# A change to a kernel

A Trainium2 kernel in Tile. Each change is traced through the code before it is run; then its result is given, and at the end why.

## The inputs

From the reference program:

~~~python
D_MODEL = 1024
BATCH = 1
SEQ = 512
DEPTH = 2
CHUNK = 64
SGU_GROUPS = 4
SGU_GROUP_DIM = 64
SGU_WIDTH = SGU_GROUPS * SGU_GROUP_DIM
SGU_BLOCK = 128
RET_HEADS = 4
RET_KDIM = 64
RET_VDIM = 64
POOL_WINDOWS = (2, 4, 8, 16)
POOL_GROUP_DIM = 64
POOL_WIDTH = 4 * POOL_GROUP_DIM
MLA_HEADS = 4
MLA_Q_RANK = 256
MLA_KV_RANK = 128
MLA_NOPE_DIM = 64
MLA_ROPE_DIM = 32
MLA_V_DIM = 64
Q_BLOCK = 128
ROPE_BASE = 10000.0
N_BRANCH = 4
BRANCH_WIDTH = 256
D_FF = 2816
PLE_DIM = 256
ALPHA = (2 * DEPTH) ** 0.25
BETA = (8 * DEPTH) ** -0.25
LN_EPS = 1e-5
RMS_EPS = 1e-6
GN_EPS = 1e-5
IN_SIZES = (SGU_WIDTH, SGU_WIDTH,
            RET_HEADS * RET_KDIM, RET_HEADS * RET_KDIM, RET_HEADS * RET_VDIM, RET_HEADS * RET_VDIM,
            POOL_WIDTH,
            MLA_Q_RANK, MLA_KV_RANK, MLA_ROPE_DIM,
            N_BRANCH * D_MODEL)
IN_COLS = sum(IN_SIZES)
kernel_name = 'hybrid_gated_streaming_block'
~~~

The reference program's inputs, by name, type and shape:

~~~text
x: float32 [1, 512, 1024]
p: float32 [2, 1, 512, 256]
positions: int32 [1, 512]
ffn1_up: float32 [2, 1024, 5632]
ffn1_down: float32 [2, 2816, 1024]
ln1_g: float32 [2, 1024]
ln1_b: float32 [2, 1024]
w_in: float32 [2, 1024, 6304]
sgu_ln_g: float32 [2, 256]
sgu_ln_b: float32 [2, 256]
sgu_w: float32 [2, 4, 128, 128]
sgu_b: float32 [2, 4, 128]
pool_w: float32 [2, 4, 64, 64]
pool_scale: float32 [2, 256]
mla_q_norm: float32 [2, 256]
mla_kv_norm: float32 [2, 128]
mla_w_uq: float32 [2, 256, 384]
mla_w_ukv: float32 [2, 128, 512]
w_branch: float32 [2, 4, 256, 1024]
w_out: float32 [2, 1024, 1024]
ln2_g: float32 [2, 1024]
ln2_b: float32 [2, 1024]
ffn2_up: float32 [2, 1024, 5632]
ffn2_down: float32 [2, 2816, 1024]
w_ple_gate: float32 [2, 1024, 1024]
w_ple: float32 [2, 256, 1024]
ln3_g: float32 [2, 1024]
ln3_b: float32 [2, 1024]
~~~

## The kernel

This version passes the check below. Parts that the changes do not touch are left out, as marked.

~~~python
import math
from contextlib import ExitStack
import numpy as np
import concourse.bass as bass
import concourse.tile as tile
from concourse import mybir
F32 = mybir.dt.float32
F32R = mybir.dt.float32r
I32 = mybir.dt.int32
AF = mybir.ActivationFunctionType
ALU = mybir.AluOpType
AX = mybir.AxisListType
PSUM = bass.MemoryType.PSUM
DRAM = bass.MemoryType.DRAM
P = 128
D = 1024
KD = D // P
SEQ = 512
NT = SEQ // P
DEPTH = 2
NFF = 22
ALPHA2 = 2.0 * float(np.float32((2 * DEPTH) ** 0.25))
CHUNKS = ((0, 6), (6, 12), (12, 18), (18, 22))
HT = SEQ // 2
HK = KD // 2
# ... lines 26 to 31 stand in the diff
        self.gen, self.ready, self.done = gen, 0.0, False
class Weave:
    def __init__(self):
        self.now, self.chains, self.depth = 0.0, [], 0
    def tick(self, us):
        self.now += us
        if self.depth == 0:
            for c in list(self.chains):
                if not c.done and c.ready <= self.now:
                    self.step(c)
    def step(self, c):
        self.depth += 1
        try:
            wait = next(c.gen)
            c.ready = self.now + wait
        except StopIteration:
            c.done = True
            self.chains.remove(c)
        self.depth -= 1
    def spawn(self, gen):
        c = Chain(gen)
        self.chains.append(c)
        self.step(c)
        return c
    def need(self, *cs):
        for c in cs:
            while not c.done:
                self.now = max(self.now, c.ready)
                self.step(c)
class Trunk:
    def __init__(self, tc, ctx, t):
# ... lines 63 to 65 left out
        self.ring = pool(name="ring", bufs=1)
        self.small = pool(name="small", bufs=4)
# ... lines 68 to 70 left out
        self.qh, self.ql = [c.tile([P, 7, HK, HT], F32R, tag=q, name=q) for q in ("qh", "ql")]
        self.z = [c.tile([P, D], F32, tag=f"z{i}", name=f"z{i}") for i in range(NT)]
# ... lines 73 to 75 left out
        self.more, self.nslot, self.nstage = None, 0, 0
        self.scratch = [self.dram.tile([P, D], F32, tag=f"xs{i}", name=f"xs{i}") for i in range(NT)]
        self.w = Weave()
    def bank(self, name, shape=None):
        return self.psum.tile(shape or [P, 512], F32, tag="b", name=name)
# ... lines 81 to 83 left out
        return [p.tile([P, 1024], F32R, tag=q, name=q, bufs=n) for q in ("whi", "wlo")]
# ... lines 85 to 87 left out
        return p.tile([P, 1024], F32, tag="stage", name="stage", bufs=n)
    def halves(self, src, n):
        h, lo = self.slot()
        self.split(h[:, :n], lo[:, :n], src[:, :n])
        return h, lo
    def weights(self, src, n=1024):
        s = self.stage()
        self.nc.sync.dma_start(out=s[:, :n], in_=src)
        return self.halves(s, n)
    def mm3(self, ps, lh, ll, rh, rl, start, stop, **more):
        mm = self.nc.tensor.matmul
        mm(ps, lh, rl, start=start, stop=False, **more)
        mm(ps, ll, rh, start=False, stop=False, **more)
        mm(ps, lh, rh, start=False, stop=stop, **more)
        self.w.tick(3 * max(ps.free_size() / 2370.0, 0.105))
    def mm(self, ps, l, r, start, stop):
        self.nc.tensor.matmul(ps, l, r, start=start, stop=stop)
# ... lines 105 to 108 left out
    def split(self, hi, lo, src):
        self.nc.scalar.copy(hi, src)
        self.nc.vector.tensor_tensor(lo, src, hi.bitcast(F32), op=ALU.subtract)
# ... lines 112 to 117 left out
        return self.extra.enter_context(self.tc.tile_pool(name="more", bufs=1, reuse_waits="tile"))
    def rstd(self, var, eps, n, name):
        nc = self.nc
        r = self.small.tile([P, n], F32, tag="rs" + name, name="rs" + name)
# ... lines 122 to 124 left out
    def begin(self, up, fp):
        v = self.nc.vector
        ws = [self.slot() for _ in range(4)]
        raw = [self.stage() for q in range(4)]
        ps = [self.bank("up") for _ in range(4)]
        warm = fp.tile([P, 2, SEQ], F32, tag="cc", name="warm", bufs=3)
        self.nc.vector.memset(warm, 0.0)
        warm = warm[:, 0].bitcast(F32R)
        for _ in range(12):
            self.nc.tensor.matmul(ps[3], warm[:, :P], warm, start=True, stop=True)
        xs = [fp.tile([P, HK, SEQ], F32, tag="h", name=f"x0_{q}", bufs=3) for q in range(2)]
        def part(w, q, k):
            c = 512 * (q // 2) + P * (k % HK)
            return w[2 * (q % 2) + k // HK][:, c:c + P]
        for kk in range(KD // 2):
            x = xs[kk // 2][:, 2 * (kk % 2):2 * (kk % 2) + 2, :]
            def weight(q):
                c = 512 * (q // 2) + 256 * (kk % 2)
                n, c = 2 * (q % 2) + kk // 2, slice(c, c + 256)
                self.nc.sync.dma_start(out=raw[n][:, c], in_=up[0][:, n, c])
                self.split(ws[n][0][:, c], ws[n][1][:, c], raw[n][:, c])
            weight(0)
            for j in range(2):
                k = 2 * kk + j
                self.nc.sync.dma_start(out=x[:, j, :], in_=self.t["xT"][:, k, :])
                sl = (slice(None), slice(0, 4, 3) if k < HK else slice(1, 3), k % HK, slice(None))
                self.split(self.qh[sl], self.ql[sl], x[:, j, :].rearrange("p (c n) -> p c n", c=2))
            for q in range(1, 4):
                weight(q)
        for kk in range(KD // 2):
            for q, p in enumerate(ps):
                for k in (2 * kk, 2 * kk + 1):
                    for c in range(2):
                        h, lo = self.x(k, c)
                        self.mm3(p[:, c * HT:(c + 1) * HT], part([w[0] for w in ws], q, k),
                                 part([w[1] for w in ws], q, k), h, lo, k == 0 and c == 0, k == KD - 1,
                                 skip_group_check=True)
        for j in range(0, HK, 2):
            b = [[xs[r][:, j:j + 2, c * HT:(c + 1) * HT] for c in range(2)] for r in range(2)]
            t = self.sums(2)
            v.tensor_tensor(t[0], b[0][0], b[0][1], op=ALU.subtract)
            self.combine(t, b[0][1], b[1][0], b[1][1])
            for c in range(4):
                self.split(self.qh[:, 3 + c, j:j + 2, :], self.ql[:, 3 + c, j:j + 2, :], t[c])
        return ps
    def sums(self, nk):
        a, b = [self.stage().rearrange("p (c k n) -> p c k n", c=2, k=nk) for _ in range(2)]
        return [a[:, 0], b[:, 0], a[:, 1], b[:, 1]]
    def combine(self, t, b12, b21, b22):
        v = self.nc.vector
        v.tensor_tensor(t[2], b22, b12, op=ALU.subtract)
        v.scalar_tensor_tensor(t[1], t[0], -1.0, b22, op0=ALU.mult, op1=ALU.subtract)
        v.scalar_tensor_tensor(t[3], t[1], -1.0, b21, op0=ALU.mult, op1=ALU.subtract)
    def blocks(self, src, n):
        add = lambda o, x, y: self.nc.vector.tensor_tensor(o[:, :n], x[:, :n], y[:, :n], op=ALU.add)
# ... lines 180 to 183 left out
        early = (yield) or self.more is None
        a11 = get(0)
        yield self.halves(a11, n)
        a12 = get(1)
        yield self.halves(a12, n)
# ... lines 189 to 195 left out
        yield self.halves(a11, n)
        yield self.halves(s1, n)
        yield self.halves(a21, n)
# ... lines 199 to 201 left out
        yield self.halves(a12, n)
        yield self.halves(a22, n)
    def unit(self, src, n, tok, c11, c12, c22, early=False):
        nc = self.nc
        v = nc.vector
        sides, wide = (2, n // 4) if tok else (n // 512, HT)
        bank = lambda q: self.bank(q, [P, sides * wide])
        both = lambda ps: ps.rearrange("p (j n) -> p j n", j=sides)
        ws = self.blocks(src, n)
        next(ws)
        where = {"B11": 0, "B21": 1, "B22": 2, "T1": 3, "T2": 4, "T3": 5, "T4": 6}
        def product(ps, b, first, w):
            q = where[b]
            for j in range(sides):
                if tok and q < 2:
                    self.ready(j)
                for k in range(HK):
                    if tok:
                        s, c = slice(j * P, (j + 1) * P), slice(k * wide, (k + 1) * wide)
                        ops = self.qh[:, q, k, s], self.ql[:, q, k, s], w[0][:, c], w[1][:, c]
                    else:
                        c = slice(j * 512 + k * P, j * 512 + (k + 1) * P)
                        ops = w[0][:, c], w[1][:, c], self.qh[:, q, k, :], self.ql[:, q, k, :]
                    self.mm3(ps[:, j * wide:(j + 1) * wide], *ops, first and j == 0 and k == 0, k == HK - 1,
                             skip_group_check=True)
        X, Z = bank("sX"), bank("sZ")
        self.ready(*(range(NT // 2) if not tok else ()))
        product(X, "B11", True, ws.send(early))
        nc.scalar.copy(c11, both(X))
        product(Z, "B21", True, next(ws))
        v.tensor_tensor(c11, both(Z), c11, op=ALU.add)
        yield
        self.ready(*range(NT))
        Y = bank("sY")
        product(X, "T2", False, next(ws))
        nc.scalar.copy(c12, both(X))
        product(Y, "T1", True, next(ws))
        nc.scalar.copy(c22, both(Y))
        product(X, "T3", False, next(ws))
        v.scalar_tensor_tensor(c22, both(X), -1.0, c22, op0=ALU.mult, op1=ALU.subtract)
        product(Y, "B22", False, next(ws))
        v.tensor_tensor(c12, both(Y), c12, op=ALU.add)
        product(X, "T4", False, next(ws))
        yield both(X)
    def tok_unit(self, src, n, raw, early=False):
# ... lines 247 to 249 left out
        yield
        self.nc.scalar.activation(raw[:, 0:2, w:], next(u), AF.Copy, scale=-1.0)
        yield
# ... lines 253 to 256 left out
    def trig(self, scratch):
# ... lines 258 to 261 left out
        two_pi = 2.0 * math.pi
        def parts(v, n, bits):
            out = []
            for _ in range(n):
                m, e = math.frexp(v)
                q = math.trunc(m * 2 ** bits) / 2 ** bits * 2.0 ** e
                out.append(q)
# ... lines 269 to 276 left out
        if scratch is not None:
# ... lines 278 to 288 left out
            def rnd(k, src, scale):
                v.tensor_scalar(k, src, scale, magic, op0=ALU.mult, op1=ALU.add)
# ... lines 291 to 304 left out
            v.tensor_tensor(s, r, e, op=ALU.subtract)
# ... lines 306 to 308 left out
            v.tensor_tensor(r, r, e, op=ALU.subtract)
# ... lines 310 to 320 left out
            v.tensor_scalar(s, s, -1.0, 0.5 * math.pi, op0=ALU.mult, op1=ALU.add)
# ... lines 322 to 325 left out
    def load_gb(self, gb, l, which):
        self.aside(gb[:, 0, :], self.t[f"ln{which}_g"][l].partition_broadcast(P))
        self.aside(gb[:, 1, :], self.t[f"ln{which}_b"][l].partition_broadcast(P))
    def affine(self, gb, i):
        z, pin = self.z[i], self.tc.keep_in_program_order
        pin(self.nc.vector.tensor_tensor(z, z, gb[:, 0, :], op=ALU.mult))
        pin(self.nc.vector.tensor_tensor(z, z, gb[:, 1, :], op=ALU.add))
    def gains(self, l, which):
        gb = self.small.tile([P, 2, KD], F32, tag="gbT", name="gbT", bufs=2)
        self.aside(gb, self.t["lnT"][l, which - 1])
        return gb
    def stats(self, z, i, half):
        if half == 0:
            self.st[i] = self.small.tile([P, 2, 6], F32, tag="st", name="st", bufs=5)
        self.nc.vector.bn_stats(self.st[i][:, half, :], z[:, half * 512:(half + 1) * 512])
    def norm_last(self, z, i, g, b):
        nc = self.nc
        mv = self.small.tile([P, 2], F32, tag="mv", name="mv")
        nc.vector.bn_aggr(mv, self.st[i])
        r = self.rstd(mv[:, 1:2], 4e-5, 1, "ln")
        cols = [slice(j * 512, (j + 1) * 512) for j in range(2)]
        for c in cols:
            nc.vector.scalar_tensor_tensor(z[:, c], z[:, c], mv[:, 0:1], g[:, c], op0=ALU.subtract, op1=ALU.mult)
        for c in cols:
            nc.vector.scalar_tensor_tensor(z[:, c], z[:, c], r[:, 0:1], b[:, c], op0=ALU.mult, op1=ALU.add)
            nc.sync.dma_start(out=self.t["out"][i][:, c], in_=z[:, c])
# ... lines 352 to 365 stand in the diff
            self.split(part(self.qh, q), part(self.ql, q), src)
        yield 6.5
        for j in range(2):
            ps = self.bank("lnT", [P, 4, P])
# ... lines 370 to 380 stand in the diff
        (h11, l11), (h21, l21), (h22, l22), (h12, l12) = [
            (self.qh[:, q].bitcast(F32), self.ql[:, q].bitcast(F32)) for q in range(4)]
        t1, t2, t3, t4 = t
        def put(q, src):
            self.split(self.qh[:, q], self.ql[:, q], src)
        v.tensor_tensor(t1, h11, h12, op=sub)
        v.tensor_tensor(t1, t1, l12, op=sub)
        v.tensor_tensor(t1, t1, l11, op=add)
        v.scalar_tensor_tensor(t2, t1, -1.0, h22, op0=ALU.mult, op1=sub)
        v.tensor_tensor(t2, t2, l22, op=sub)
        put(4, t2)
        v.tensor_tensor(t3, h22, h12, op=sub)
        v.tensor_tensor(t3, t3, l12, op=sub)
        v.tensor_tensor(t3, t3, l22, op=add)
        put(5, t3)
        v.scalar_tensor_tensor(t4, t2, -1.0, h21, op0=ALU.mult, op1=sub)
# ... lines 397 to 402 stand in the diff
        q = ((0, 3), (1, 2))[k // HK][c]
        return self.qh[:, q, k % HK, :], self.ql[:, q, k % HK, :]
    def tok_proj(self, name, src, n):
        ws = [self.weights(src[pr], 2 * n) for pr in range(4)]
        for i in range(NT):
            self.ready(i)
            s = slice((i % 2) * P, (i % 2 + 1) * P)
            ps = self.bank(name)
            for k in range(KD):
                w, m = ws[k // 2], slice((k % 2) * n, (k % 2 + 1) * n)
                h, lo = self.x(k, i // 2)
                self.mm3(ps[:, :n], h[:, s], lo[:, s], w[0][:, m], w[1][:, m], k == 0, k == KD - 1)
            yield i, ps
    def ready(self, *toks):
        if self.ln:
            self.w.need(*(self.ln[i] for i in toks))
    def ffn(self, l, which, last):
        pool = lambda n: self.tc.tile_pool(name=f"{n}{l}{which}", bufs=1, reuse_waits="tile")
        if which == 2:
            with pool("ple") as pp:
                self.ple(l, self.z, pp)
        with pool("ffn") as fp:
            self.ffn_body(l, which, last, fp, self.z)
    def ffn_body(self, l, which, last, fp, z):
# ... lines 427 to 433 stand in the diff
        def finish(pr, cc, X, nb):
            nc.scalar.activation(cc, cc, AF.Silu)
            h[pr] = fp.tile([P, 2, 2, SEQ], F32R, tag="h", name="hp", bufs=3)
            v.scalar_tensor_tensor(side(cc[:, 0]), X, -1.0, side(cc[:, 0]), op0=ALU.mult, op1=ALU.mult)
            v.tensor_tensor(cc[:, 1], cc[:, 1], nb, op=ALU.mult)
            halves = lambda x: x.rearrange("p j (c n) -> p c j n", c=2)
            self.split(halves(h[pr][:, 0]), halves(h[pr][:, 1]), cc.rearrange("p c (j n) -> p c j n", j=2))
        def down(k0, k1, first):
            prs = range(k0 // 2, k1 // 2)
            for half in range(2):
                ps = [self.bank(f"dn{i}") for i in range(NT)]
                for pr in prs:
                    w = self.weights(dn[pr, half])
                    for i in range(NT):
                        for j in range(2):
                            s, m = slice(i * P, (i + 1) * P), slice(j * 512, (j + 1) * 512)
                            self.mm3(ps[i], h[pr][:, 0, j, s], h[pr][:, 1, j, s], w[0][:, m], w[1][:, m],
# ... lines 451 to 457 left out
        def down_last(k0, k1, gb):
            prs = range(k0 // 2, k1 // 2)
            self.nslot = 4
            ws = {(pr, half): self.weights(dn[pr, half]) for half in range(2) for pr in prs}
            self.ln = []
            for i in range(NT):
# ... lines 464 to 467 left out
                for half, pr in order:
                    if pr == prs[0]:
                        ps[half] = self.bank(f"dn{i}")
                    w = ws[pr, half]
                    for j in range(2):
                        s, m = slice(i * P, (i + 1) * P), slice(j * 512, (j + 1) * 512)
                        self.mm3(ps[half], h[pr][:, 0, j, s], h[pr][:, 1, j, s], w[0][:, m], w[1][:, m],
# ... lines 475 to 477 left out
                        v.tensor_tensor(zs, zs, ps[half], op=ALU.add)
                        self.stats(z[i], i, half)
                if last:
                    self.norm_last(z[i], i, gb[:, 0, :], gb[:, 1, :])
                else:
                    self.ln.append(self.w.spawn(self.norm(z[i], i, gb, which == 1)))
        def rows(at=l):
            gb = fp.tile([P, 2, D], F32, tag="h", name="gb", bufs=3)
            self.load_gb(gb, at, 3)
            return gb
        if which == 1 and l:
            gb = rows(l - 1)
        for ci, (k0, k1) in enumerate(CHUNKS):
            first, tail = ci == 0, ci == len(CHUNKS) - 1
            if tail:
# ... lines 493 to 512 stand in the diff
                cc = fp.tile([P, 2, SEQ], F32, tag="cc", name="cc", bufs=3)
                nb = fp.tile([P, SEQ], F32, tag="nb", name="nb", bufs=2)
# ... lines 515 to 539 stand in the diff
        gb = pp.tile([P, 2, D], F32, tag="gb", name="gb")
        self.load_gb(gb, l, 2)
        for half in range(2):
            ph, pl = [q.rearrange("p (k n) -> p k n", k=2) for q in self.weights(t["pT"][l])]
            wp = self.weights(t["wple"][l, half])
            for i in range(NT):
                s = slice(i * P, (i + 1) * P)
                pw = self.bank("pw")
                for k in range(2):
                    m = slice(k * 512, (k + 1) * 512)
                    self.mm3(pw, ph[:, k, s], pl[:, k, s], wp[0][:, m], wp[1][:, m], k == 0, k == 1)
                nc.scalar.copy(pws[half][:, i, :], pw)
        for half in range(2):
            for i, pg in self.tok_proj("pg", t["wpg"][l, :, half], 512):
                if half == 0:
                    self.affine(gb, i)
                tg = pp.tile([P, 512], F32, tag="tg", name="tg", bufs=2)
                nc.scalar.activation(tg, pg, AF.Tanh, scale=0.5)
# ... lines 558 to 560 left out
        self.right_sums(self.four([self.stage() for _ in range(4)]))
    def rope(self, o, x, i, half, col, pool, nh):
        c = self.cos[:, i, col:col + half].unsqueeze(1).to_broadcast([P, nh, half])
        s = self.sin[:, i, col:col + half].unsqueeze(1).to_broadcast([P, nh, half])
        tt = pool.tile([P, 2, nh, half], F32, tag="t2", name="rt", bufs=T2)
        t1, t2 = tt[:, 0], tt[:, 1]
# ... lines 567 to 572 left out
        v.tensor_tensor(o1, o1, t1, op=ALU.subtract)
        v.tensor_tensor(o2, o2, t2, op=ALU.add)
    def to_feature(self, y, src, i):
        ps = self.bank("yT", [P, 2, P])
        for k in range(2):
            self.transpose(ps[:, k, :], src[:, k * P:(k + 1) * P])
        sl = (slice(None), slice(0, 2), slice(i * P, (i + 1) * P))
        self.split(y[0][sl], y[1][sl], ps)
    def mix(self, l):
        nc, t, tc = self.nc, self.t, self.tc
        spawn, need = self.w.spawn, self.w.need
        with ExitStack() as outer:
            op_ = outer.enter_context(ExitStack())
            op = op_.enter_context(tc.tile_pool(name=f"mixo{l}", bufs=1, reuse_waits="tile"))
            def pair(b):
                return [op.tile([P, 2, SEQ], F32R, tag=f"y{j}", name=f"y{b}{j}", bufs=2) for j in range(2)]
            accs = {f: self.z[f // 2][:, (f % 2) * 512:(f % 2 + 1) * 512] for f in range(KD)}
            def branch(b, y, first=False, final=None):
                v = nc.vector
                for q in range(2):
                    wb = self.weights(t["wbr"][l, b, q])
                    G = op.tile([P, 4, SEQ], F32, tag="gate", name="gate")
                    a, c = slice(0, HT), slice(HT, SEQ)
                    u = self.unit(t["wg"][l, b, q], 1024, False, G[:, 0:2, a], G[:, 0:2, c], G[:, 2:4, c])
                    next(u)
                    nc.scalar.activation(G[:, 2:4, a], next(u), AF.Tanh, scale=-0.5)
                    nc.scalar.activation(G[:, 0:2, :], G[:, 0:2, :], AF.Tanh, scale=0.5)
                    nc.scalar.activation(G[:, 2:4, c], G[:, 2:4, c], AF.Tanh, scale=0.5)
                    for j in range(4):
                        f = 4 * q + j
                        ps = self.bank("br")
                        for k in range(2):
                            m = slice((2 * j + k) * P, (2 * j + k + 1) * P)
                            self.mm3(ps, wb[0][:, m], wb[1][:, m], y[0][:, k, :], y[1][:, k, :], k == 0, k == 1)
                        out = accs[f] if first else G[:, j, :]
                        v.scalar_tensor_tensor(out, G[:, j, :], 1.0, ps, op0=ALU.add, op1=ALU.mult)
                        if not first:
                            v.tensor_tensor(accs[f], accs[f], G[:, j, :], op=ALU.add)
                        if final is not None:
                            self.split(final[:, 0, f, :], final[:, 1, f, :], accs[f])
            with tc.tile_pool(name=f"chain{l}", bufs=1, reuse_waits="tile") as cp:
                y2, y0 = pair(2), pair(0)
# ... lines 615 to 621 stand in the diff
                y3 = pair(3)
                c3 = self.mla(l, cp, y3)
                branch(0, y0)
                raw = {}
                for q in ("qk", "vg"):
                    raw[q] = cp.tile([P, NT, 512], F32, tag="big8", name=q, bufs=3)
                    for u in self.tok_unit(t["w" + q][l], 1024, raw[q]):
                        pass
                need(c3[0])
                need(*c3[1])
                y1 = pair(1)
                c1 = self.retention(l, cp, y1, raw["qk"], raw["vg"])
                branch(3, y3)
                need(c1[0])
                need(*c1[1])
            z = self.z
            with tc.tile_pool(name=f"tail{l}", bufs=1, side="right", reuse_waits="tile") as mp:
                mg = mp.tile([P, 2, KD, SEQ], F32R, tag="mg", name="mg")
                gb = mp.tile([P, 2, D], F32, tag="gb", name="gb")
                self.load_gb(gb, l, 1)
# ... lines 642 to 646 left out
                for half in range(2):
                    ps = [self.bank(f"wo{i}") for i in range(NT)]
                    def mm(pr, w, i):
                        for k in (2 * pr, 2 * pr + 1):
                            s, m = slice(i * P, (i + 1) * P), slice((k % 2) * 512, (k % 2 + 1) * 512)
                            self.mm3(ps[i], mg[:, 0, k, s], mg[:, 1, k, s], w[0][:, m], w[1][:, m],
                                     k == 0, k == KD - 1)
# ... lines 654 to 658 left out
                    for pr in range(4 - len(late)):
                        w = self.weights(t["wo"][l, pr, half])
                        for i in range(NT):
                            mm(pr, w, i)
                    for i in range(0 if half else NT):
                        self.affine(gb, i)
                    if half:
                        self.more, self.nslot, self.ln = more, 4, []
                    ws = {pr: self.weights(t["wo"][l, pr, half]) for pr in late}
                    for i in range(NT):
                        for pr in late:
                            mm(pr, ws[pr], i)
                        add(i)
                        if half:
                            self.ln.append(spawn(self.norm(z[i], i, gT, False)))
    def mla_begin(self, l, cp):
        self.ml = cp.tile([P, NT, 416], F32, tag="big8", name="mlap", bufs=3)
        for i, ps in self.tok_proj("mlap", self.t["wm"][l], 416):
            self.nc.scalar.copy(self.ml[:, i], ps[:, :416])
    def mla(self, l, cp, y):
# ... lines 679 to 686 left out
        def heads(i, ps):
            s = slice(i * P, (i + 1) * P)
            ss = self.small.tile([P, 2], F32, tag="ss", name="ss")
            cn = cp.tile([P, 384], F32, tag="t2", name="cn", bufs=T2)
            nc.scalar.activation(cn[:, :256], ps[:, :256], AF.Square, accum_out=ss[:, 0:1])
            nc.scalar.activation(cn[:, 256:], ps[:, 256:384], AF.Square, accum_out=ss[:, 1:2])
# ... lines 693 to 698 left out
            yield 5.5
            pt = self.bank("cT", [P, 3, P])
# ... lines 701 to 704 left out
            self.split(ch, cl, pt)
            if not up:
                up.extend((self.weights(t["w_uq"][l], 768), self.weights(t["w_ukv"][l], 512)))
            wq, wkv = up
            yield 2.5
            pq = self.bank("pq", [P, 4, 96])
            for k in range(2):
                m = slice(384 * k, 384 * k + 384)
                self.mm3(pq.rearrange("p h d -> p (h d)"), ch[:, k, :], cl[:, k, :], wq[0][:, m], wq[1][:, m],
                         k == 0, k == 1)
            qs = cp.tile([P, 4, 96], F32, tag="t2", name="qs", bufs=T2)
            nc.scalar.copy(qs[:, :, :64], pq[:, :, :64])
            self.rope(qs[:, :, 64:], pq[:, :, 64:], i, 16, 32, cp, 4)
            pk = self.bank("pk", [P, 4, P])
            self.mm3(pk.rearrange("p h d -> p (h d)"), ch[:, 2, :], cl[:, 2, :], wkv[0][:, :512], wkv[1][:, :512],
                     True, True)
            ks = cp.tile([P, 4, 96], F32, tag="t2", name="ks", bufs=T2)
            nc.scalar.copy(ks[:, :, :64], pk[:, :, :64])
            nc.gpsimd.tensor_copy(ks[:, :, 64:], kpe[:, i, :].unsqueeze(1).to_broadcast([P, 4, 32]))
            v.tensor_copy(vs[:, i], pk[:, :, 64:])
            yield 3.0
            for src, dst, sc in ((qs, qT, QSCALE), (ks, kT, 1.0)):
                pt = self.bank("qkT", [P, 4, P])
                for h in range(4):
                    self.transpose(pt[:96, h, :], src[:, h, :])
                nc.scalar.activation(dst[:96, :, s], pt[:96], AF.Copy, scale=sc)
        def finish(i, pv, sm):
# ... lines 732 to 738 stand in the diff
            a, bq = [], []
            items = [(i, h) for i in range(NT) for h in range(4)]
            state = {}
            for step in range(len(items) + 2):
                if step < len(items):
                    i, h = items[step]
                    n = (i + 1) * P
                    self.w.need(*ready[:i + 1])
                    sc = self.bank("sc")
                    self.mm(sc[:, :n], qT[:96, h, i * P:n], kT[:96, h, :n], True, True)
                    if h == 0:
                        state[i] = (self.small.tile([P, 4], F32, tag="sm", name="sm"), self.bank("pv", [P, 4, 64]))
                    sm = state[i][0]
                    v.memset(sc[0:64, n - 64:n], -1e30)
                    mx = self.small.tile([P, 1], F32, tag="mx", name="mx")
                    v.tensor_reduce(mx, sc[:, :n], axis=AX.X, op=ALU.max, negate=True)
                    pr = cp.tile([P, SEQ], F32, tag="t2", name="pr", bufs=T2)
                    nc.scalar.activation(pr[:, :n], sc[:, :n], AF.Exp, bias=mx, accum_out=sm[:, h:h + 1])
                    a.append((i, h, pr))
                if bq:
# ... lines 759 to 762 left out
                    if h == 3:
                        fin.append(self.w.spawn(finish(i, pv, sm)))
                if step >= 1 and step <= len(items):
                    i, h, pr = a.pop(0)
                    n = (i + 1) * P
                    pt = self.bank("prT")
                    for j in range(i + 1):
                        self.transpose(pt[:, j * P:(j + 1) * P], pr[:, j * P:(j + 1) * P])
                    pT = cp.tile([P, SEQ], F32, tag="t2", name="pT", bufs=T2)
                    v.tensor_copy(pT[:, :n], pt[:, :n])
                    bq.append((i, h, pT))
                yield 3.0
        fin = []
        up = []
        qT = cp.tile([P, 4, SEQ], F32, tag="big8", name="qT", bufs=3)
        kT = cp.tile([P, 4, SEQ], F32, tag="big8", name="kT", bufs=3)
        ready = [self.w.spawn(heads(i, raw[:, i])) for i in range(NT)]
        return self.w.spawn(attend(ready)), fin
    def retention(self, l, cp, y, qk, vg):
# ... lines 782 to 796 left out
        def heads(i):
            x = qk[:, i].rearrange("p (h d) -> p h d", d=64)
            self.rope(x, x, i, 32, 0, cp, 8)
            yield 3.0
        ready = [self.w.spawn(heads(i)) for i in range(NT)]
        def finish(i, o, far):
            yt = cp.tile([P, 4, 64], F32, tag="t2", name="yt", bufs=T2)
            if far is not None:
                v.tensor_tensor(yt, far, per_head(1), op=ALU.mult)
                v.tensor_tensor(yt, yt, o, op=ALU.add)
                o = yt
            sb = self.small.tile([P, 4, 6], F32, tag="gst", name="gst", bufs=2)
            mv = self.small.tile([P, 4, 2], F32, tag="gmv", name="gmv", bufs=2)
            for h in range(4):
                v.bn_stats(sb[:, h, :], o[:, h, :])
                v.bn_aggr(mv[:, h, :], sb[:, h, :])
            r = self.rstd(mv[:, :, 1], 1e-5, 4, "gn")
# ... lines 814 to 820 stand in the diff
            for i in range(NT):
                self.w.need(ready[i])
                x = qk[:, i]
                kz = cp.tile([P, 4, P], F32, tag="t2", name="kz", bufs=T2)
                qf = cp.tile([P, 2, P], F32, tag="t2", name="qf", bufs=T2)
                nc.gpsimd.memset(kz[64:, 0:4:2, :], 0.0)
                nc.gpsimd.memset(kz[:64, 1:4:2, :], 0.0)
                pt = self.bank("rT", [P, 4, P])
                for k in range(4):
                    self.transpose(pt[:, k, :], x[:, k * P:(k + 1) * P])
                nc.scalar.copy(qf, pt[:, 0:2, :])
                nc.scalar.copy(kz[:64, 0:4:2, :], pt[:64, 2:4, :])
                nc.scalar.copy(kz[64:, 1:4:2, :], pt[64:, 2:4, :])
                if i < 3:
                    ke = cp.tile([P, 4, 64], F32, tag="t2", name="ke", bufs=T2)
                    v.tensor_tensor(ke, x[:, 256:].rearrange("p (h d) -> p h d", d=64), per_head(0), op=ALU.mult)
                    ke = ke.rearrange("p h d -> p (h d)")
                yield 2.5
                sc = self.bank("rs", [P, 4, P])
# ... lines 840 to 844 left out
                if i:
                    far = self.bank("rf", [P, 4, 64])
                    for pr in range(2):
                        self.mm(far[:, 2 * pr:2 * pr + 2, :], qf[:, pr, :], st[(i - 1) % 2][:, pr, :], True, True)
                if i < 3:
                    kv = self.bank("rkv", [P, 2, P])
                    for pr in range(2):
                        c = slice(pr * P, (pr + 1) * P)
                        self.mm(kv[:, pr, :], ke[:, c], vg[:, i, c], True, True)
                    for pr in range(2):
                        for e in range(2):
                            c = slice(64 * e, 64 * e + 64)
# ... lines 857 to 861 left out
                yield 3.0
                o = self.bank("ro", [P, 4, 64])
                for h in range(4):
                    self.mm(o[:, h, :], sd[:, h, :], vg[:, i, h * 64:(h + 1) * 64], True, True)
                fin.append(self.w.spawn(finish(i, o, far)))
                yield 1.0
        fin = []
        return self.w.spawn(attend()), fin
    def sgu(self, l, cp, y):
        nc, t = self.nc, self.t
        v = nc.vector
        wT = cp.tile([P, 4, P], F32, tag="swT", name="swT")
        gb = cp.tile([P, 4, P], F32, tag="sgb", name="sgb").rearrange("p (a c) b -> p a (c b)", a=2)
        bs = cp.tile([P, 4], F32, tag="sbs", name="sbs")
        self.aside(wT, t["sgu_wT"][l])
        nc.gpsimd.affine_select(wT, wT, pattern=[[0, 4], [1, P]], base=0, channel_multiplier=-1,
                                compare_op=ALU.is_ge, fill=0.0)
        self.aside(gb[:, 0, :], t["sgu_ln_g"][l].partition_broadcast(P))
        self.aside(gb[:, 1, :], t["sgu_ln_b"][l].partition_broadcast(P))
        self.aside(bs, t["sgu_bT"][l])
        uv = cp.tile([P, NT, 512], F32, tag="big8", name="uv", bufs=3)
        for i, ps in self.tok_proj("suv", t["wuv"][l], 512):
# ... lines 884 to 892 stand in the diff
            mv = self.small.tile([P, 2], F32, tag="smv", name="smv")
            vv = uv[:, i, 256:]
            v.bn_stats(st, vv)
            v.bn_aggr(mv, st)
            r = self.rstd(mv[:, 1:2], 1e-5, 1, "sg")
            v.scalar_tensor_tensor(vv, vv, mv[:, 0:1], gb[:, 0, :], op0=ALU.subtract, op1=ALU.mult)
            v.scalar_tensor_tensor(vv, vv, r[:, 0:1], gb[:, 1, :], op0=ALU.mult, op1=ALU.add)
        def mixing():
            yield 14.0
            ys = cp.tile([P, NT, 256], F32, tag="t4", name="ys", bufs=1)
            for g in range(4):
                ps = self.bank("smx", [P, NT, 64])
                self.mm(ps, wT[:, g, :], uv[:, :, 256 + g * 64:256 + (g + 1) * 64], True, True)
                v.scalar_tensor_tensor(ys[:, :, g * 64:(g + 1) * 64], ps, bs[:, g:g + 1],
                                       uv[:, :, g * 64:(g + 1) * 64], op0=ALU.add, op1=ALU.mult)
            yield 6.0
            for i in range(NT):
                self.to_feature(y, ys[:, i, :], i)
                yield 1.0
        return self.w.spawn(mixing())
    def pooling(self, l, cp, y):
# ... lines 914 to 917 left out
        for gi in range(4):
            q = slice((gi % 2) * 64, (gi % 2 + 1) * 64)
# ... lines 920 to 924 left out
        def windows(m, ps):
            z = cp.tile([P, 16 + SEQ], F32, tag="t2", name="pz", bufs=T2)
            s1 = cp.tile([P, 16 + SEQ], F32, tag="t2", name="ps1", bufs=T2)
            s2 = cp.tile([P, 16 + SEQ], F32, tag="t2", name="ps2", bufs=T2)
# ... lines 929 to 932 left out
            for step in range(1 + 2 * m):
                v.tensor_tensor(nxt[:, 16:], cur[:, 16:], cur[:, 16 - sh:16 - sh + SEQ], op=ALU.add)
                cur, nxt, sh = nxt, (s2 if nxt is s1 else s1), sh * 2
            v.tensor_tensor(nxt[64:, 16:], cur[64:, 16:], cur[64:, 16 - sh:16 - sh + SEQ], op=ALU.add)
            v.tensor_copy(nxt[:64, 16:], cur[:64, 16:])
            pl = cp.tile([P, SEQ], F32, tag="t2", name="ppl", bufs=T2)
            v.scalar_tensor_tensor(pl, nxt[:, 16:], inv[:, m, 16:17], z[:, 16:], op0=ALU.mult, op1=ALU.subtract)
            v.tensor_tensor(pl[:, :16], nxt[:, 16:32], inv[:, m, :16], op=ALU.mult)
            v.tensor_tensor(pl[:, :16], pl[:, :16], z[:, 16:32], op=ALU.subtract)
            yield 13.0
            po = self.bank("ppo")
            self.mm(po, wp[:, m, :], pl, True, True)
            hi, lo = y[0][:, m, :], y[1][:, m, :]
            nc.scalar.activation(hi, po, AF.Copy, scale=psc[:, m:m + 1])
            v.scalar_tensor_tensor(lo, po, psc[:, m:m + 1], hi.bitcast(F32), op0=ALU.mult, op1=ALU.subtract)
        cs = []
        for m in range(2):
            w = self.weights(t["wp"][l, m])
            ps = self.bank("pp")
            self.ready(*range(NT))
            for c in range(2):
                for k in range(KD):
                    q = slice(k * P, (k + 1) * P)
                    self.mm3(ps[:, c * HT:(c + 1) * HT], w[0][:, q], w[1][:, q], *self.x(k, c),
                             k == 0 and c == 0, k == KD - 1, skip_group_check=True)
            cs.append(self.w.spawn(windows(m, ps)))
# ... lines 959 to 991 left out
def layout(a):
# ... lines 993 to 995 left out
    x = a["x"].reshape(SEQ, D)
    o["x"] = x.reshape(NT, P, D)
    o["xT"] = x.reshape(SEQ, KD, P).transpose(2, 1, 0)
    o["pT"] = a["p"].reshape(L, SEQ, 2, P).transpose(0, 3, 2, 1).reshape(L, P, 2 * SEQ)
    o["pos"] = a["positions"].reshape(NT, P).T
    def stat(w, nm):
        lead, nk = w.shape[:-2], w.shape[-2] // P
        n = len(lead)
        w = w.reshape(*lead, nk, P, nm, P)
        w = w.transpose(*range(n), n + 2, n + 1, n, n + 3)
        return w.reshape(*lead, nm, P, nk * P)
# ... lines 1007 to 1010 left out
    for q in (1, 2):
        w = a[f"ffn{q}_up"].reshape(L, 2, 4, P, 2, NFF // 2, 2, P)
        o[f"up{q}"] = w.transpose(0, 5, 3, 4, 1, 6, 2, 7).reshape(L, NFF // 2, P, 4, D)
        o[f"dn{q}"] = mov(a[f"ffn{q}_down"], 512)
    w = a["w_in"]
    def feat(w, sides):
        lead = w.shape[:-2]
        w = w.reshape(*lead, 2, HK, P, 2, sides, P)
        n = len(lead)
        w = w.transpose(*range(n), n + 2, n + 3, n, n + 4, n + 1, n + 5)
        return w.reshape(*lead, P, 4, sides * 512)
    def tok(w):
        m = w.shape[-1] // 2
        w = w.reshape(L, 2, HK, P, 2, m).transpose(0, 3, 4, 1, 2, 5)
        return w.reshape(L, P, 4, HK * m)
# ... lines 1026 to 1030 left out
    o["wg"] = feat(w[:, :, 2208:].reshape(L, D, 8, 512).transpose(0, 2, 1, 3), 2).reshape(L, 4, 2, P, 4, D)
    o["wbr"] = (stat(a["w_branch"], KD).reshape(L, 4, 2, 4, P, 256).transpose(0, 1, 2, 4, 3, 5)
                .reshape(L, 4, 2, P, D))
# ... lines 1034 to 1042 left out
    ln = np.stack([np.stack([a[f"ln{q}_{k}"] for k in "gb"], 1) for q in (1, 2, 3)], 1)
    o["lnT"] = ln.reshape(L, 3, 2, KD, P).transpose(0, 1, 4, 2, 3)
# ... lines 1045 to 1049 left out
def kernel(**inputs):
# ... lines 1051 to 1056 left out
    t["out"] = nc.dram_tensor("out", (NT, P, D), F32, kind="ExternalOutput").ap()
# ... lines 1058 to 1060 left out
    return np.asarray(r.results[0]["out"]).reshape(1, SEQ, D)
~~~

## The check

Each version is built for the chip and then run in the instruction-level simulator with its race detector on. The run must end, and the outputs must be finite and agree with the reference within bounds. A version can fail by a data race, a semaphore race, a deadlock, NaN or inf, wrong values, a read of memory that it has not written, or a refusal by the build. The simulator fills memory that was never written with NaN and refuses most reads of bytes that still belong to an earlier tile. Tile gives a tile its slot at its first write; tiles of one tag take their slots in the order in which the code first writes them, while other ready work may be reordered; a deadlock over slots is found when the kernel is built. The race detector takes semaphore waits and drains, with what follows from them, as order. Queue order serves between TensorE's matmuls and transposes, except in the row-tile case below; on another engine it does not order a compute instruction's write after an earlier compute instruction's read, whatever the distance. It also counts as data races, when nothing orders them, two engines on one PSUM bank and 32-partition quadrant, reads included; two matmuls from different row tiles of one tiling mode into one bank and quadrant; and two Pool instructions in which different Q7 cores both read or both write the same 16 partitions, the cores being counted from each operand's start partition. A wait on an engine's compute instruction covers its earlier compute instructions. Most reads of SBUF or PSUM bytes last written under another tensor's name are refused, padding included.

## Change 1, to the kernel above

~~~diff
--- before.py
+++ after.py
@@ -26,6 +26,7 @@
 T2 = 7
 LATE = 4
 GELU_C = math.sqrt(2.0 / math.pi)
+CUBE = math.sqrt(0.044715)
 QSCALE = float(np.float32(96.0 ** -0.5))
 class Chain:
     def __init__(self, gen):
@@ -352,14 +353,13 @@
     def norm(self, z, i, gb, keep):
         nc = self.nc
         mv = self.small.tile([P, 2], F32, tag="mv", name="mv")
-        nm = self.small.tile([P, 1], F32, tag="nm", name="nm")
         nc.vector.bn_aggr(mv, self.st[i])
         r = self.rstd(mv[:, 1:2], 4e-5, 1, "ln")
-        nc.vector.scalar_tensor_tensor(nm, mv[:, 0:1], -1.0, r, op0=ALU.mult, op1=ALU.mult)
-        for c in (slice(0, 512), slice(512, D)):
-            nc.scalar.activation(z[:, c], z[:, c], AF.Identity, scale=r[:, 0:1], bias=nm[:, 0:1])
+        nc.vector.tensor_scalar(z, z, mv[:, 0:1], r[:, 0:1], op0=ALU.subtract, op1=ALU.mult)
+        xf = None
         if keep:
             self.aside(self.scratch[i], z)
+            xf = z.rearrange("p (k n) -> p k n", k=KD)
         s = slice((i % 2) * P, (i % 2 + 1) * P)
         part = lambda x, q: x[:, q, :, s]
         def put(q, src):
@@ -370,11 +370,12 @@
             for q in range(4):
                 k = 4 * j + q
                 self.transpose(ps[:, q, :], z[:, k * P:(k + 1) * P])
+            out = xf[:, 4 * j:4 * j + 4, :] if keep else ps
             for q in range(4):
                 k = 4 * j + q
-                nc.scalar.activation(ps[:, q, :], ps[:, q, :], AF.Identity, scale=gb[:, 0, k:k + 1],
+                nc.scalar.activation(out[:, q, :], ps[:, q, :], AF.Identity, scale=gb[:, 0, k:k + 1],
                                      bias=gb[:, 1, k:k + 1])
-            put(j if i < NT // 2 else 3 - j, ps)
+            put(j if i < NT // 2 else 3 - j, out)
             yield 1.0
     def right_sums(self, t):
         v, sub, add = self.nc.vector, ALU.subtract, ALU.add
@@ -397,6 +398,21 @@
         v.tensor_tensor(t4, t4, l21, op=sub)
         put(6, t4)
         put(3, t1)
+    def row_sums(self):
+        v, sub = self.nc.vector, ALU.subtract
+        done = []
+        for i in range(NT // 2):
+            a, b = [q.rearrange("p (r k n) -> p r k n", r=2, k=HK) for q in (self.z[i], self.z[i + 2])]
+            (b11, b21), (b12, b22) = [(q[:, 0], q[:, 1]) for q in (a, b)]
+            v.tensor_tensor(b11, b11, b12, op=sub)
+            v.tensor_tensor(b12, b22, b12, op=sub)
+            v.scalar_tensor_tensor(b22, b11, -1.0, b22, op0=ALU.mult, op1=sub)
+            v.scalar_tensor_tensor(b21, b22, -1.0, b21, op0=ALU.mult, op1=sub)
+            done.append((b11, b22, b12, b21))
+        for q in (1, 2, 3, 0):
+            for i, t in enumerate(done):
+                s = slice(i * P, (i + 1) * P)
+                self.split(self.qh[:, 3 + q, :, s], self.ql[:, 3 + q, :, s], t[q])
     def four(self, tiles):
         return [q.rearrange("p (k n) -> p k n", k=HK) for q in tiles]
     def x(self, k, c):
@@ -427,7 +443,7 @@
         nc, t = self.nc, self.t
         v = nc.vector
         up, dn = t[f"up{which}"][l], t[f"dn{which}"][l]
-        lead = 2 if which == 1 else 0
+        lead = (2 + 2 * l) if which == 1 else 0
         alpha = ALPHA2 if which == 1 else None
         h = {}
         side = lambda q: q.rearrange("p (j n) -> p j n", j=2)
@@ -493,20 +509,21 @@
                 gb = rows() if last else self.gains(l, 1 if which == 1 else 3)
             if first and lead:
                 if l == 0:
-                    ps = self.begin(up, fp)
+                    self.lead(self.begin(up, fp), h, fp, 0)
                 else:
-                    ws = [self.weights(up[0][:, q, :]) for q in range(4)]
-                    ps = [self.bank("up") for _ in range(4)]
-                    for c in range(2):
-                        self.ready(2 * c, 2 * c + 1)
-                        for q, p in enumerate(ps):
-                            for k in range(KD):
-                                w, m = ws[2 * (q % 2) + k // HK], 512 * (q // 2) + P * (k % HK)
-                                xh, xl = self.x(k, c)
-                                self.mm3(p[:, c * HT:(c + 1) * HT], w[0][:, m:m + P], w[1][:, m:m + P], xh, xl,
-                                         k == 0 and c == 0, k == KD - 1, skip_group_check=True)
+                    ws = [[self.weights(up[r][:, q, :]) for q in range(4)] for r in range(2)]
+                    for r in range(2):
+                        ps = [self.bank("up") for _ in range(4)]
+                        for c in range(2):
+                            self.ready(2 * c, 2 * c + 1)
+                            for q, p in enumerate(ps):
+                                for k in range(KD):
+                                    w, m = ws[r][2 * (q % 2) + k // HK], 512 * (q // 2) + P * (k % HK)
+                                    xh, xl = self.x(k, c)
+                                    self.mm3(p[:, c * HT:(c + 1) * HT], w[0][:, m:m + P], w[1][:, m:m + P], xh, xl,
+                                             k == 0 and c == 0, k == KD - 1, skip_group_check=True)
+                        self.lead(ps, h, fp, r)
                     self.right_sums(self.four([self.stage() for _ in range(4)]))
-                self.lead(ps, h, fp)
                 k0 = lead
             units = []
             for tt in range(k0, k1, 2):
@@ -515,25 +532,25 @@
                 u = self.unit(up[tt // 2], 1024, False, side(cc[:, 0]), side(cc[:, 1]), side(nb))
                 units.append((tt, u, cc, nb))
             for tt, u, cc, nb in units:
-                if lead and l == 0 and tt == 2 * lead:
+                if lead and l == 0 and tt == 4:
                     self.constants(z[3])
                     self.load_rows(t["x"])
                 next(u)
                 finish(tt // 2, cc, next(u), nb)
-                for i in range(NT) if lead and l and tt == 2 else ():
+                for i in range(NT) if lead and l and tt == lead else ():
                     self.affine(gb, i)
             k0 = CHUNKS[ci][0]
             if tail:
                 down_last(k0, k1, gb)
             else:
                 down(k0, k1, first)
-    def lead(self, ps, h, fp):
-        h[0] = fp.tile([P, 2, 2, SEQ], F32R, tag="h", name="hp", bufs=3)
+    def lead(self, ps, h, fp, r):
+        h[r] = fp.tile([P, 2, 2, SEQ], F32R, tag="h", name="hp", bufs=3)
         cc = fp.tile([P, 2, SEQ], F32, tag="cc", name="cc", bufs=3)
         for q in range(2):
             self.nc.scalar.activation(cc[:, q], ps[2 * q], AF.Silu)
             self.nc.vector.tensor_tensor(cc[:, q], cc[:, q], ps[2 * q + 1], op=ALU.mult)
-        self.split(h[0][:, 0], h[0][:, 1], cc)
+        self.split(h[r][:, 0], h[r][:, 1], cc)
     def ple(self, l, z, pp):
         nc, t = self.nc, self.t
         pws = [pp.tile([P, NT, 512], F32, tag=f"pws{q}", name="pws") for q in range(2)]
@@ -615,7 +632,7 @@
                 c0 = self.sgu(l, cp, y0)
                 c2 = self.pooling(l, cp, y2)
                 self.mla_begin(l, cp)
-                self.right_sums(self.four(self.z))
+                self.row_sums()
                 need(*c2)
                 branch(2, y2, True)
                 need(c0)
@@ -732,7 +749,7 @@
             v.reciprocal(sm, sm)
             yt = cp.tile([P, 4, 64], F32, tag="t2", name="yt", bufs=T2)
             v.tensor_tensor(yt, pv, sm.unsqueeze(2).to_broadcast([P, 4, 64]), op=ALU.mult)
-            yield 1.5
+            yield 4.0
             self.to_feature(y, yt.rearrange("p h e -> p (h e)"), i)
         def attend(ready):
             yield 3.0
@@ -814,7 +831,7 @@
             v.tensor_tensor(yt, o, mv[:, :, 0:1].to_broadcast([P, 4, 64]), op=ALU.subtract)
             v.tensor_tensor(yt, yt, r.unsqueeze(2).to_broadcast([P, 4, 64]), op=ALU.mult)
             v.tensor_tensor(yt, yt, vg[:, i, 256:].rearrange("p (h e) -> p h e", e=64), op=ALU.mult)
-            yield 6.0
+            yield 9.0
             self.to_feature(y, yt.rearrange("p h e -> p (h e)"), i)
         def attend():
             yield 2.0
@@ -884,9 +901,8 @@
             xh = cp.tile([P, 512], F32, tag="t2", name="sxh", bufs=T2)
             sq = cp.tile([P, 512], F32, tag="t2", name="ssq", bufs=T2)
             nc.scalar.activation(xh, ps, AF.Copy, scale=0.5)
-            nc.scalar.activation(sq, ps, AF.Square)
-            v.tensor_scalar(sq, sq, 0.044715, 1.0, op0=ALU.mult, op1=ALU.add)
-            v.tensor_tensor(sq, sq, xh, op=ALU.mult)
+            nc.scalar.activation(sq, ps, AF.Square, scale=CUBE)
+            v.scalar_tensor_tensor(sq, sq, 1.0, xh, op0=ALU.add, op1=ALU.mult)
             nc.scalar.activation(sq, sq, AF.Tanh, scale=2.0 * GELU_C)
             v.scalar_tensor_tensor(uv[:, i, :], sq, 1.0, xh, op0=ALU.add, op1=ALU.mult)
             st = self.small.tile([P, 6], F32, tag="sst", name="sst")
~~~

### Trace

1. The diff, hunk by hunk.
   - `CUBE`: a constant.
   - `norm`: the `nm` tile goes. One VectorE `tensor_scalar` normalises `z`. With `keep`, gains are written into `z` (`xf`) instead of the `lnT` bank.
   - `row_sums`: new, in place on `z[0..3]`; it writes `qh/ql` indices 3 to 6.
   - `ffn_body`: `lead` becomes 4 for layer 1. There are two lead rounds, eight `self.weights`, and two sets of four `up` banks.
   - Units loop: the constants trigger becomes `tt == 4`; the affine trigger becomes `tt == lead`.
   - `lead(..., r)`: writes `h[r]`, tag `h`, bufs 3.
   - `mix`: calls `row_sums`.
   - Two `yield` waits grow (4.0 and 9.0), with `yt` live across them (tag `t2`, 7 slots).
   - `sgu`: GELU is refactored.

2. `norm` arithmetic. `tensor_scalar(z, z, mv[:, 0:1], r[:, 0:1], subtract, mult)` gives (z − mean)·rstd, as the old scale and bias did. Both pointer scalars are F32, which meets the Trainium skill's VectorE rule that two scalars share a dtype. `mv` and `r` are written just before. This closes.

3. Does writing `xf` destroy what is still to be read? For j = 0 the transposes read `z[:, 0:512]` into `ps`, then the activations write `z[:, 0:512]`. For j = 1 both use columns 512 to 1023, so nothing unread is overwritten. The `aside` copy of `z` to `scratch[i]` comes earlier in the code, so it is a tracked read before the write. `put` takes a [P,4,128] source from SBUF, matching `x[:, q, :, s]`. Without `keep`, `out = ps` as before.

4. `row_sums` algebra. `z[i]` now holds eight feature blocks of 128 tokens; r = 0 or 1 is the feature half. Tiles i = 0, 1 are the first token half and i + 2 the second.
   - `b11` becomes b11−b12, which is t1.
   - `b12` becomes b22−b12, which is t3.
   - `b22` becomes −t1−b22, which is t2.
   - `b21` becomes −t2−b21, which is t4.

   The tuple (t1, t2, t3, t4) goes to indices 3, 4, 5, 6, as `right_sums` does with `put(3,t1)`, `put(4,t2)`, `put(5,t3)`, `put(6,t4)`. Columns `s` for i = 0, 1 fill all 256.

5. Is `z` transposed in full by then, and is index 3 free? `pooling` runs `self.ready(*range(NT))`, so every norm chain is done. `pooling`, `sgu` and `mla_begin` read index 3 through `self.x` earlier in the code. `branch(2, y2, True)` writes `z` only after. Both directions are tracked accesses, so this closes.

6. `sgu`. Square with scale √0.044715 gives 0.044715·x², and `(sq + 1) * xh` equals the removed pair. Closed.

7. The longer waits: can `t2` run out of its 7 slots?
   - Retention: one token tile takes 2.5 + 3.0 + 1.0 = 6.5. `yt0` is born at 7.5 and lives to 16.5; `yt1` is born at 14 and lives to 23. At 15 come `kz`, `qf`, `ke`: five live, at most six if the hidden `sd` uses the tag.
   - `branch(3, y3)` ticks about 2·(56·0.324 + 8·0.648) ≈ 46.7, so `attend`, near 28, and the last `finish`, near 36, complete there and not under `need`.
   - MLA: `pr`, `pT`, their successors and one or two `yt` stay at or below seven.

   Closed.

8. Layer 0's FFN. `lead` is 2 and `begin` returns the banks to `lead(..., 0)`. `tt == 4` equals the old `2 * lead`. Nothing else moves there.

9. Layer 1's lead rounds. Round 0 takes four banks, then round 1 four more, eight in all, with `lead` reading round 0 in between. All `ready` calls fall in round 0, so no `lnT` bank competes in round 1. Both rounds read index 3 before `right_sums` overwrites it. Eight weight pairs are requested before the first matmul. The slot count is in left-out lines. If fewer exist, round 0's matmuls do not depend on round 1's splits, so the code shows no cycle there.

10. Tag `h`, layer 1, `which == 1`, by first write:
    - `gb = rows(l - 1)`: `fp.tile([P, 2, D], F32, tag="h", name="gb", bufs=3)`, first written by `load_gb`: slot 1.
    - `lead(ps, h, fp, 0)`: `h[0]`, slot 2.
    - `lead(ps, h, fp, 1)`: `h[1]`, slot 3.
    - Units: `range(4, 6, 2)` gives only tt = 4; `finish(2, ...)` allocates `h[2]`: a fourth tile for three slots.

    `h[0]` and `h[1]` are read by `down(0, 6, True)`, after the loop. So `h[2]` can only take `gb`'s slot.

11. Who frees `gb`? Its last readers are `self.affine(gb, i)`, under `tt == lead`, that is tt = 4, on the line after `finish(tt // 2, cc, next(u), nb)`. Before the change, affine followed tt = 2: the tiles were `gb`, `h[0]`, `h[1]`, then affine, and only then `h[2]`. The change moves affine behind the write that needs its slot.

12. Could the scheduler hoist affine ahead of that write? Affine reads only `z[i]` and `gb`, both ready, so an unpinned instruction could run first. But `affine` wraps both operations in `pin`, `tc.keep_in_program_order`. In program order, VectorE first has the split's `tensor_tensor(lo, src, hi...)` of `h[2]`. That needs ScalarE's `copy(hi, src)`, which is the first write of `h[2]` and waits for a slot.

    The cycle is: the copy waits for `gb`'s release; the release waits for affine; affine, held in program order, waits for the earlier VectorE split; the split waits for the copy. What the pin is exactly relative to is not printed. Taken by its name, nothing breaks the cycle. If it orders only pinned instructions among themselves, affine hoists and the build goes through.

13. Remaining slots: `cc` takes two in the leads and one in the unit, three of three, in order. At the tail, two `h` tiles and the gains (tag `gbT`) fit.

14. Weighing. The algebra, the in-place transposes and the wait lengths close. The one fault is the fourth `h` tile, written before the pinned last read of `gb`. It does not depend on data or timing and would be met while the kernel is built. The doubt is only the reach of the pin. The forecast is a deadlock over the `h` slots in layer 1's first FFN.

Verdict before the run: it deadlocks (chance of passing: 30 in 100).

### Result

The version deadlocked.

~~~text
DeadlockException: Deadlock detected!
Tile whi_12729 (needed by I-12731, InstTensorCopy from kernel.py::111) is waiting for a slot of tag 'whi' (without tag= or offset=, a tile's tag is its name) of pool 'more' (bufs=2); all of that tag's slots are held by whi_12491, whi_12529.
Tile hp_12412 (needed by I-12415, InstTensorCopy from kernel.py::111) is waiting for a slot of tag 'h' of pool 'ffn11' (bufs=3); all of that tag's slots are held by gb_11666, hp_11957, hp_12161.
Tile whi_12788 (needed by I-12790, InstTensorCopy from kernel.py::111) is waiting for a slot of tag 'whi' (without tag= or offset=, a tile's tag is its name) of pool 'ring' (bufs=5); all of that tag's slots are held by whi_12559, whi_12589, whi_12631, whi_12662, whi_12700.
Tile stage_12920 (needed by I-12921, InstTensorTensor from kernel.py::180) is waiting for a slot of tag 'stage' (without tag= or offset=, a tile's tag is its name) of pool 'ring' (bufs=5); all of that tag's slots are held by stage_12660, stage_12692, stage_12694, stage_12696, stage_12853.
If the tiles on a line above must be live at the same time, raise bufs= for their tag or give some of them another tag.
  line 1074, in kernel: with tile.TileContext(nc) as tc:
~~~

## Trying a fix

Steps 10 to 12 found this: `hp_12412` is `h[2]`, and `gb_11666`, `hp_11957`, `hp_12161` are the rows, `h[0]` and `h[1]` in `ffn11`. The `whi` and `stage` waits are likely queued behind it. The repair must put the pinned affine before `finish` writes `h[2]`.

~~~diff
--- before.py
+++ after.py
@@ -537,7 +537,7 @@
                     self.load_rows(t["x"])
                 next(u)
-                finish(tt // 2, cc, next(u), nb)
                 for i in range(NT) if lead and l and tt == lead else ():
                     self.affine(gb, i)
+                finish(tt // 2, cc, next(u), nb)
             k0 = CHUNKS[ci][0]
             if tail:
~~~

The last reads of `gb` now stand before the split of `h[2]` and need only `z` and `gb`, so the slot comes free without that split. Both lead rounds have called `ready` for all token tiles, and `down` still follows the affine. No tile is added. The remaining risks are a ring shortage of its own behind the other message lines, and a race or wrong value elsewhere in the change that the build failure hid. Chance of passing: 85 in 100.

The patched version passed the check.

The run confirms that the `h` cycle is gone and that the check finds no second fault behind it; the patched version was not run on a chip. The patch cures the fault: it reorders without adding waits or tiles and keeps four lead columns. It gives up affine's place behind `finish`. By the same reading, affine before the first `next(u)` would also release `gb` in time. The repair did not have to be one of order, as the try has it: a fourth buffer for the tag `h`, or another tag for the rows, would break the cycle too, where the memory has room. None of these was run. That the `whi` and `stage` waits were backlog rested on left-out lines; the pass agrees.

## Why change 1 failed

A tile that takes the slot of an earlier tile of its tag waits for that tile's last reader, so where no other slot comes free, a reader held in program order must not stand behind an instruction that depends on the write that needs the slot. The rule comes from the slots of a tag and from `tc.keep_in_program_order`, read by its name and by the two runs. Before the change, `lead` was 2 and affine ran at tt == 2, ahead of the first write of `h[2]`.

On a chip. The build stops while the instructions are being ordered, so no program exists and nothing reaches a chip.

The trace in hindsight. Steps 10 to 12 decided it, and the patched version bears them out: with the affine ahead of `finish` the build goes through.

Step 9 is false in "All `ready` calls fall in round 0": `self.ready(2 * c, 2 * c + 1)` stands inside `for r in range(2)`, so it is called in both rounds, and in round 1 it finds the chains done.

Step 12 left open whether the pin reaches only other pinned instructions; the first result speaks against that reading. Step 9's slot counts and step 7's `sd` rested on left-out lines, and step 7's MLA bound of seven was not counted out. Step 7's retention times are also early: they add up only the yields, and at the first tile `self.w.need(ready[i])` moves the clock on to the 3.0 that `heads` yields. The move to 3.0 alone shifts both `yt` tiles alike and leaves the count as it was.

To carry over. When a change moves a tile's last reader or another tile's first write within a tag, list that tag's tiles in order of first write and check that the last reader of the one to be freed does not wait, through its data or through being pinned to program order, for the write that needs its slot.
